# A change to a kernel

A Trainium2 kernel in Tile for eight cores. Each change is traced through the code before it is run; then its result is given, and at the end why.

## The inputs

From the reference program:

~~~python
D_MODEL = 2048
BATCH = 1
SEQ = 256
DEPTH = 1
HEAD_DIM = 128
N_HEADS_TOTAL = D_MODEL // HEAD_DIM
NA_HEADS = N_HEADS_TOTAL // 2
GQA_HEADS = N_HEADS_TOTAL - NA_HEADS
GQA_KV_HEADS = max(1, GQA_HEADS // 4)
NA_WIDTH = NA_HEADS * HEAD_DIM
GQA_WIDTH = GQA_HEADS * HEAD_DIM
GQA_KV_WIDTH = GQA_KV_HEADS * HEAD_DIM
MIX_WIDTH = NA_WIDTH + GQA_WIDTH
IN_PROJ_WIDTH = 3 * NA_WIDTH + GQA_WIDTH + 2 * GQA_KV_WIDTH
GRID_W = 64
NA_KH_MAX = 8
NA_KW = 16
Q_BLOCK = 128
ROPE_THETA = 10000.0
D_FF = ((8 * D_MODEL // 3) + 255) // 256 * 256
CONV_W = 3
EPS = 1e-6
kernel_name = "hybrid_natten_gqa_convffn_encoder"
_drawn_inputs = setup_float32
def setup_float32(seed: int = 0) -> dict:
    key = jax.random.key(0)
    ks = jax.random.split(key, 16)
    f32 = jnp.float32
    def nrm(k, shape, scale):
        return jax.random.normal(k, shape, f32) * scale
    def gain(k, shape):
        return 1.0 + 0.02 * jax.random.normal(k, shape, f32)
    return {
        "x": jax.random.normal(ks[0], (BATCH, SEQ, D_MODEL), f32),
        "ln1_g": gain(ks[1], (DEPTH, D_MODEL)),
        "w_in": nrm(ks[2], (DEPTH, D_MODEL, IN_PROJ_WIDTH), D_MODEL ** -0.5),
        "na_rpb": nrm(ks[3], (DEPTH, NA_HEADS, 2 * NA_KH_MAX - 1, 2 * NA_KW - 1), 0.1),
        "q_norm_g": gain(ks[4], (DEPTH, HEAD_DIM)),
        "k_norm_g": gain(ks[5], (DEPTH, HEAD_DIM)),
        "na_out_g": gain(ks[6], (DEPTH, NA_WIDTH)),
        "gqa_out_g": gain(ks[7], (DEPTH, GQA_WIDTH)),
        "w_out": nrm(ks[8], (DEPTH, MIX_WIDTH, D_MODEL), MIX_WIDTH ** -0.5),
        "ln2_g": gain(ks[9], (DEPTH, D_MODEL)),
        "w_up": nrm(ks[10], (DEPTH, D_MODEL, 2 * D_FF), D_MODEL ** -0.5),
        "conv_w": nrm(ks[11], (DEPTH, CONV_W, 2 * D_FF), CONV_W ** -0.5),
        "conv_b": nrm(ks[12], (DEPTH, 2 * D_FF), 0.02),
        "w_down": nrm(ks[13], (DEPTH, D_FF, D_MODEL), D_FF ** -0.5),
        "final_g": gain(ks[14], (D_MODEL,)),
    }
def setup_float32(seed=0):
    import zlib
    import numpy as np
    out = dict(_drawn_inputs(seed))
    spreads = {}
    factors = {'q_norm_g': 5.338,
     'k_norm_g': 4.671,
     'na_out_g': 5.085,
     'gqa_out_g': 5.213,
     'ln2_g': 4.785,
     'conv_b': 5.165,
     'final_g': 2.792}
    for name, (base, spread) in spreads.items():
        noise = np.random.default_rng([zlib.crc32(name.encode()), seed]).standard_normal(out[name].shape)
        drawn = base * np.exp(spread * noise) if base else spread * noise
        out[name] = __import__('jax').numpy.asarray(drawn.astype(out[name].dtype))
    for name, factor in factors.items():
        out[name] = (out[name] * factor).astype(out[name].dtype)
    return out
def setup_inputs():
    return {k: jnp.asarray(v).astype(jnp.bfloat16) for k, v in setup_float32(0).items()}
~~~

## The kernel

This version passes the check below.

~~~python
import numpy as np
import ml_dtypes
from concourse import bass, mybir
from concourse.libnrt import PhysicalAddress, get_dma_mask_from_physical, logical_to_physical_core_id
AF = mybir.ActivationFunctionType
ALU = mybir.AluOpType
AX = mybir.AxisListType
BF = mybir.dt.bfloat16
FH = mybir.dt.float16
F32 = mybir.dt.float32
ET = mybir.EngineType
ALL8 = ("core_a", "core_b", "hbm")
COL8 = ("hbm", "core_a", "core_b")
D = 2048
EPS = 1e-6
SC = float(128 ** -0.5)
def input_shard_spec():
    return {
        "x": (None, None, "hbm"),
        "ln1_g": (None, "hbm"),
        "w_in": (None, "hbm", None),
        "na_rpb": (None, ALL8, None, None),
        "na_out_g": (None, ALL8),
        "gqa_out_g": (None, ALL8),
        "w_out": (None, None, COL8),
        "ln2_g": (None, COL8),
        "w_down": (None, None, COL8),
        "final_g": (COL8,),
    }
def _tables():
    t = np.arange(256)
    row, col = (t // 64).astype(np.float32), (t % 64).astype(np.float32)
    inv = 1.0 / (np.float32(10000.0) ** (np.arange(0, 64, 2, dtype=np.float32) / 64))
    ang = np.concatenate([row[:, None] * inv[None], col[:, None] * inv[None]], -1)
    cos, sin = np.cos(ang), np.sin(ang)
    cs = np.stack([cos, sin], 1).reshape(2, 128, 2, 64).transpose(1, 0, 2, 3).reshape(128, 256)
    c = np.arange(64)
    st = np.clip(c - 8, 0, 48)
    inside = (c[None] >= st[:, None]) & (c[None] < st[:, None] + 16)
    mask = np.where(inside, 0.0, -1.0).astype(np.float32)
    mask = np.concatenate([mask[::-1], mask[::-1]], 0)
    flip = np.kron(np.eye(2), np.eye(64)[::-1])
    return [np.ascontiguousarray(a.astype(np.float16)) for a in (cs, np.concatenate([mask, flip], 1))]
def kernel(tc, ins, outs):
    nc = tc.nc
    out = outs[0]
    PE, DV, AC, GP, SP = nc.tensor, nc.vector, nc.scalar, nc.gpsimd, nc.sync
    ident_d = nc.inline_tensor(np.eye(128, dtype=ml_dtypes.bfloat16), name="ident_c")
    tab_d, tab2_d = [nc.inline_tensor(a, name=f"tab_c{i}") for i, a in enumerate(_tables())]
    scr = nc.dram_tensor("rpb_scr", [15, 128], BF)
    with (
        tc.sbuf_pool(name="sb", bufs=1) as sb,
        tc.sbuf_pool(name="wk", bufs=2) as wk,
        tc.psum_pool(name="ps", bufs=1) as ps,
    ):
        def T(shape, dt, name, tag=None):
            return sb.tile(shape, dt, name=name, tag=tag or name)
        def acc(shape, dt=F32, bufs=5):
            return ps.tile(shape, dt, name="acc", tag="acc", bufs=bufs)
        def tpt(shape, dt=BF):
            return ps.tile(shape, dt, name="tp", tag="tp", bufs=2)
        ctx = tc.manual_schedule(engines={ET.PE, ET.Activation, ET.DVE, ET.Pool})
        ctx.__enter__()
        wz = T([128, 256], BF, "wz")
        DV.memset(wz[:], 0.0)
        wm = ps.tile([128, 256], F32, name="wm", tag="wm", bufs=1)
        def warm(n):
            for _ in range(n):
                PE.matmul(wm[:], wz[:, 0:128], wz[:], start=True, stop=True)
        warm(18)
        xf = T([128, 2, 1024], BF, "xf")
        xv = ins["x"][0].rearrange("(t p) c -> p t c", p=128)
        ident = T([128, 128], BF, "ident")
        GP.dma_start(out=ident[:], in_=ident_d[:])
        tv = T([12, 128], BF, "tv")
        GP.dma_start(out=tv[0:8, :], in_=ins["ln1_g"][0].rearrange("(k p) -> k p", p=128))
        for e, t in ((SP, 0), (AC, 1)):
            e.dma_start(out=xf[:, t], in_=xv[:, t])
        AC.preload_act_table_set("natural_log_exp_and_others")
        pid = nc.sync.partition_id()
        pid_a = nc.scalar.partition_id()
        pid_v = nc.vector.partition_id()
        eps = T([128, 1], F32, "eps")
        DV.memset(eps[:], EPS)
        ones_b = T([128, 1], BF, "ones_b")
        DV.memset(ones_b[:], 1.0 / 1024)
        ones_f = T([128, 128], F32, "ones_f")
        DV.memset(ones_f[:], 1.0)
        win = T([128, 8, 1280], BF, "win", "big")
        wi = ins["w_in"][0].rearrange("(k p) c -> p k c", p=128)
        pr = pid // 2
        kv = pid // 4
        CH = ((0, 3), (3, 3), (6, 2))
        def load_in(c, w, ks, src):
            SP.dma_start(out=win[:, ks, c:c + w], in_=wi[:, ks, bass.ds(src, w)])
        tab = T([128, 256], FH, "tab")
        tab2 = T([128, 192], FH, "tab2")
        for k0, kn in CH:
            ks = slice(k0, k0 + kn)
            load_in(1024, 256, ks, pr * 256 + 3072)
            for i in range(2):
                load_in(768 + i * 128, 128, ks, kv * 128 + 4096 + i * 256)
        for i in range(2):
            for k0, kn in CH:
                load_in(i * 256, 256, slice(k0, k0 + kn), pr * 256 + i * 1024)
            if i == 0:
                SP.dma_start(out=tab[:], in_=tab_d[:])
        rp = T([15, 128], BF, "rp")
        GP.memset(rp[:], 0.0)
        GP.dma_start(out=rp[:, 48:79], in_=ins["na_rpb"][0, 0])
        GP.dma_start(out=tv[8:10, :], in_=ins["ln2_g"][0].rearrange("(k p) -> k p", p=128))
        GP.dma_start(out=tv[10:11, :], in_=ins["na_out_g"][:, :])
        GP.dma_start(out=tv[11:12, :], in_=ins["gqa_out_g"][:, :])
        identf = T([128, 128], F32, "identf")
        GP.tensor_copy(identf[:], ident[:])
        gqk = T([128, 2, 128], BF, "gqk")
        braw = T([128, 2, 4, 64], BF, "braw")
        identh = T([128, 128], FH, "identh")
        flip = T([128, 128], BF, "flip")
        mask = T([128, 64], F32, "mask")
        bias = T([128, 2, 4, 64], BF, "bias")
        gqf = T([128, 2, 128], F32, "gqf")
        gqn = T([128, 2, 128], F32, "gqn")
        Ct = T([128, 2, 2, 128], FH, "Ct")
        St = T([128, 2, 2, 128], FH, "St")
        def tables0():
            GP.dma_start(out=scr[:, :], in_=rp[:])
            GP.dma_start(out=gqk[:, 0, :], in_=ins["q_norm_g"][0:1, :].broadcast_to([128, 128]))
            GP.dma_start(out=gqk[:, 1, :], in_=ins["k_norm_g"][0:1, :].broadcast_to([128, 128]))
            GP.tensor_copy(identh[:], ident[:])
            GP.tensor_scalar(out=gqf[:, 0], in0=gqk[:, 0], scalar1=SC, scalar2=None, op0=ALU.mult)
            GP.tensor_copy(gqf[:, 1], gqk[:, 1])
        def bloads():
            SP.dma_start(out=tab2[:], in_=tab2_d[:])
            for qb in range(2):
                for r in range(2):
                    src = bass.AP(tensor=scr, offset=(7 - 2 * qb - r) * 128, ap=[[1, 64], [128, 4], [1, 64]])
                    SP.dma_start(out=braw[64 * r:64 * r + 64, qb], in_=src)
        def tables():
            cst = tab[:].rearrange("p (t a c) -> p t a c", t=2, a=2)
            gv_ = gqf[:].rearrange("p q (i two) -> p q i two", two=2)
            gn_ = gqn[:].rearrange("p q (i two) -> p q i two", two=2)
            GP.tensor_scalar(out=gqn[:], in0=gqf[:], scalar1=-1.0, scalar2=None, op0=ALU.mult)
            for t in range(2):
                sv = St[:, t].rearrange("p q (i two) -> p q i two", two=2)
                cv = Ct[:, t].rearrange("p q (i two) -> p q i two", two=2)
                for e in range(2):
                    GP.tensor_tensor(out=cv[:, :, :, e], in0=cst[:, t, 0].unsqueeze(1).broadcast_to([128, 2, 64]), in1=gv_[:, :, :, e], op=ALU.mult)
                    GP.tensor_tensor(out=sv[:, :, :, e], in0=cst[:, t, 1].unsqueeze(1).broadcast_to([128, 2, 64]), in1=(gv_ if e else gn_)[:, :, :, 1 - e], op=ALU.mult)
        def btables():
            GP.tensor_copy(flip[:], tab2[:, 64:192])
            GP.tensor_scalar(out=mask[:], in0=tab2[:, 0:64], scalar1=1e30, scalar2=None, op0=ALU.mult)
            GP.tensor_tensor(out=bias[:].rearrange("p a b c -> p (a b) c"), in0=braw[:].rearrange("p a b c -> p (a b) c"),
                             in1=mask[:].unsqueeze(1).broadcast_to([128, 8, 64]), op=ALU.add)
        wout = T([128, 16, 256], BF, "wout")
        wo = ins["w_out"][0].rearrange("(k p) c -> p k c", p=128)
        wup = T([128, 16, 1408], BF, "wup")
        wtl = T([128, 16, 128], BF, "wtl")
        wu = ins["w_up"][0].rearrange("(k p) c -> p k c", p=128)
        cw = T([8, 704], BF, "cw")
        cwi, cbi = ins["conv_w"][0], ins["conv_b"]
        fg = T([128, 256], BF, "fg")
        small = []
        for h in range(2):
            small.append((cw[h * 4:h * 4 + 3, :], cwi[:, bass.ds(pid * 704 + h * 5632, 704)]))
            small.append((cw[h * 4 + 3:h * 4 + 4, :], cbi[0:1, bass.ds(pid * 704 + h * 5632, 704)]))
        def load_up(part, pairs):
            c0, cn = ((0, 384), (384, 320))[part]
            for k2 in pairs:
                for h in range(2):
                    SP.dma_start(out=wup[:, 2 * k2:2 * k2 + 2, h * 704 + c0:h * 704 + c0 + cn], in_=wu[:, 2 * k2:2 * k2 + 2, bass.ds(pid * 704 + h * 5632 + c0, cn)])
        rs = T([128, 2], F32, "rs")
        rqk = T([128, 2, 256], FH, "rqk")
        rgg = T([128, 2, 384], FH, "rgg")
        rvv = T([128, 2, 128], FH, "rvv")
        e_na = T([128, 8, 256], FH, "e_na")
        e_gq = T([128, 2, 8, 128], FH, "e_gq")
        e_sn = T([128, 8, 2], F32, "e_sn")
        e_sg = T([128, 8, 2], F32, "e_sg")
        e_x = T([128, 2, 2, 8, 128], BF, "e_x")
        e_s2 = T([128, 8, 2], F32, "e_s2")
        e_gv = [T([128, 8, 256], BF, f"e_gv{j}") for j in range(6)]
        e_o = [T([128, 8, 256], BF, f"e_o{t}") for t in range(2)]
        e_s3 = [T([128, 8, 1], F32, f"e_s3{t}") for t in range(2)]
        gv = [T([128, 256], BF, f"gv{j}") for j in range(6)]
        G8 = [list(range(8))]
        shared = [gv[5], rs, rqk, rgg, rvv, e_na, e_gq, e_sn, e_sg, e_x, e_s2, *e_gv, *e_o, *e_s3]
        with tc.collective(replica_groups=G8, sems=25, shared_outs=[t[:] for t in shared]) as cc:
            sems = list(cc.sems)
            def bcast(dst, src, s, pat="R p f -> S p R f"):
                return cc.remote_dma_broadcast_einops(dst, src, remote_sem=s, repeat=pat)
            def psend(dst, src):
                s = sems.pop(0)
                for arm in tc.SwitchCoreId([ET.Pool], n=128):
                    p = logical_to_physical_core_id(arm.logical ^ 1, 0, trn_type="TRN2")
                    pa = PhysicalAddress.from_phys(p)
                    cc.remote_dma(dst, src, remote_sem=s, pid=pa.pnc, routing_id=pa.rid,
                                  dma_engine_mask=get_dma_mask_from_physical(arm.pa.phys, p))
                cc.wait_inc(s, 16, acquire=[dst])
            def rstd(dst, mean):
                AC.activation(out=dst, in_=mean, func=AF.Ln, bias=eps[:])
                AC.activation(out=dst, in_=dst, func=AF.Exp, scale=-0.5)
            vec = T([128, 12], F32, "vec")
            tvp = tpt([128, 12])
            PE.transpose(tvp[:, 0:8], tv[0:8, :], ident[0:8, 0:8])
            DV.tensor_copy(vec[:, 0:8], tvp[:, 0:8])
            hT = T([128, 8, 256], FH, "hT")
            ssq1 = T([128, 2], F32, "ssq1")
            junk = T([128, 2, 1024], BF, "junk")
            for t in range(2):
                AC.activation(out=junk[:, t], in_=xf[:, t], func=AF.Square, scale=D ** -0.5, accum_out=ssq1[:, t:t + 1])
            psend(rs[:], ssq1[:])
            tables0()
            bloads()
            tables()
            def htrans(k2):
                tp = tpt([128, 2, 256])
                for kk in range(2):
                    k = 2 * k2 + kk
                    for t in range(2):
                        PE.transpose(tp[:, kk, t * 128:(t + 1) * 128], xf[:, t, k * 128:(k + 1) * 128], ident[:])
                for kk in range(2):
                    k = 2 * k2 + kk
                    if kk and k2 > 1:
                        AC.activation(out=hT[:, k], in_=tp[:, kk], func=AF.Copy, scale=vec[:, k:k + 1])
                    else:
                        DV.tensor_scalar(out=hT[:, k], in0=tp[:, kk], scalar1=vec[:, k:k + 1], scalar2=None, op0=ALU.mult)
            G = [acc([128, 512]) for _ in range(2)]
            Qa, Ka, VN = [acc([128, 2, 256]) for _ in range(3)]
            def proj_g(ks, ts=(0, 1)):
                for k in ks:
                    for t in ts:
                        PE.matmul(G[t][:], hT[:, k, t * 128:(t + 1) * 128], win[:, k, 768:1280], start=k == 0, stop=k == 7)
            def proj_v(ks):
                for k in ks:
                    for t in range(2):
                        PE.matmul(VN[:, t], hT[:, k, t * 128:(t + 1) * 128], win[:, k, 512:768], start=k == 0 and t == 0, stop=k == 7 and t == 1)
            def proj_qk(i, ks):
                A = (Qa, Ka)[i]
                for k in ks:
                    for hh in range(2):
                        c0 = i * 256 + hh * 128
                        PE.matmul(A[:, hh], win[:, k, c0:c0 + 128], hT[:, k], start=k == 0 and hh == 0, stop=k == 7 and hh == 1)
            htrans(0)
            warm(1)
            htrans(1)
            warm(1)
            proj_g(range(3))
            htrans(2)
            warm(1)
            htrans(3)
            ssa = T([128, 2], F32, "ssa")
            DV.tensor_tensor(out=ssa[:], in0=rs[:], in1=ssq1[:], op=ALU.add)
            r1 = T([128, 2], F32, "r1")
            rstd(r1[:], ssa[:])
            def rowcast(r, name):
                dg = T([128, 2, 128], F32, name + "d", "dg")
                for t in range(2):
                    DV.tensor_scalar(out=dg[:, t], in0=identf[:], scalar1=r[:, t:t + 1], scalar2=None, op0=ALU.mult)
                rbp = tpt([128, 256], F32)
                PE.matmul(rbp[:], ones_f[:], dg[:].rearrange("p t f -> p (t f)"), start=True, stop=True)
                rb = T([128, 256], F32, name)
                DV.tensor_copy(rb[:], rbp[:])
                return rb
            proj_g(range(3, 6))
            tvp = tpt([128, 12])
            PE.transpose(tvp[:], tv[:], ident[0:12, 0:12])
            vec2 = T([128, 12], F32, "vec2")
            DV.tensor_copy(vec2[:], tvp[:])
            for t in range(2):
                proj_g(range(6, 8), (t,))
            s_g = T([128, 2, 3, 128], FH, "s_g")
            o_g = T([128, 2, 128], FH, "o_g")
            s_v = T([128, 2, 128], FH, "s_v")
            o_v = T([128, 2, 128], FH, "o_v")
            o_qk = T([128, 2, 256], FH, "o_qk")
            s_qk = T([128, 2, 256], FH, "s_qk")
            ha, hv = pid_a % 2, pid_v % 2
            def evac(t, o, i):
                if t == 0:
                    AC.activation(out=o, in_=i, func=AF.Copy, scale=r1[:, 0:1])
                else:
                    DV.tensor_scalar(out=o, in0=i, scalar1=r1[:, 1:2], scalar2=None, op0=ALU.mult)
            for t in range(2):
                evac(t, s_g[:, t, 0:2].rearrange("p a c -> p (a c)"), G[t][:, 0:256])
                evac(t, s_g[:, t, 2], G[t][:, bass.ds((1 - (ha, hv)[t]) * 128 + 256, 128)])
            psend(rgg[:], s_g[:].rearrange("p t a c -> p t (a c)"))
            for t in range(2):
                evac(t, o_g[:, t], G[t][:, bass.ds((ha, hv)[t] * 128 + 256, 128)])
            DV.tensor_copy(win[:, 0:8:4, 512], s_g[:, :, 2, 0])
            for k0 in (0, 4):
                load_in(512, 256, slice(k0, k0 + 4), pr * 256 + 2048)
            DV.tensor_copy(wout[:, 0:16:2, 0], s_g[:, 1, 2, 0:8])
            for k0 in (8, 10, 12, 14, 0, 2, 4, 6):
                SP.dma_start(out=wout[:, k0:k0 + 2], in_=wo[:, k0:k0 + 2])
            xo = T([128, 2, 256], BF, "xo")
            DV.tensor_copy(xo[:, :, 0], s_g[:, :, 2, 0])
            SP.dma_start(out=xo[:], in_=xv[:, :, bass.ds(pr * 256, 256)])
            for o, i in small:
                SP.dma_start(out=o, in_=i)
            proj_qk(0, range(4))
            r1b = rowcast(r1, "r1b")
            proj_qk(0, range(4, 8))
            proj_qk(1, range(8))
            qk_flat = [A[:].rearrange("p h c -> p (h c)") for A in (Qa, Ka)]
            def part_qk(i):
                DV.scalar_tensor_tensor(out=s_qk[:, i], in0=qk_flat[i][:, bass.ds((1 - hv) * 256, 256)], scalar=SC if i == 0 else 1.0, in1=r1b[:], op0=ALU.mult, op1=ALU.mult)
            def own_qk(i):
                DV.scalar_tensor_tensor(out=o_qk[:, i], in0=qk_flat[i][:, bass.ds(hv * 256, 256)], scalar=SC if i == 0 else 1.0, in1=r1b[:], op0=ALU.mult, op1=ALU.mult)
            def send_v():
                for t in range(2):
                    AC.activation(out=s_v[:, t], in_=VN[:, t, bass.ds((1 - ha) * 128, 128)], func=AF.Copy, scale=r1[:, t:t + 1])
                psend(rvv[:], s_v[:])
                for t in range(2):
                    AC.activation(out=o_v[:, t], in_=VN[:, t, bass.ds(ha * 128, 128)], func=AF.Copy, scale=r1[:, t:t + 1])
                DV.tensor_copy(wup[:, 0, 0:1408:704], s_v[:, 1, 0:2])
                load_up(0, range(3))
            rg4 = rgg[:].rearrange("p t (a c) -> p t a c", a=3)
            xg = T([128, 2, 2, 128], FH, "xg")
            vs = T([128, 2, 2, 128], FH, "vs")
            sq_j = T([128, 128], BF, "sq_j")
            ssg = T([128, 2, 2], F32, "ssg")
            rg = T([128, 2, 2], F32, "rg")
            m1 = T([128, 2, 2, 128], FH, "m1")
            m2 = T([128, 2, 2, 128], FH, "m2")
            gr = T([128, 2, 2, 128], FH, "gr")
            grk = T([128, 2, 128], FH, "grk")
            qkT = [T([128, 2, 256], FH, f"qkT{g}") for g in range(2)]
            e_a, e_sa = (e_na, e_gq), (e_sn, e_sg)
            nm = [[T([128, 1], F32, f"nm{g}{qb}") for qb in range(2)] for g in range(2)]
            sm = [[T([128, 1], F32, f"sm{g}{qb}") for qb in range(2)] for g in range(2)]
            P = [[T([128, 256], FH, f"P{g}{qb}") for qb in range(2)] for g in range(2)]
            PT = [[T([128, 256], FH, f"PT{g}{kb}") for kb in range(2)] for g in range(2)]
            S = [[None] * 2 for g in range(2)]
            O = [None] * 2
            om = [T([128, 256], FH, f"om{g}") for g in range(2)]
            ssl = [T([128, 2], F32, f"ssl{g}") for g in range(2)]
            s1 = [sems.pop(0) for _ in range(3)]
            def gtrans(q):
                tp = tpt([128, 256], FH)
                for t in range(2):
                    PE.transpose(tp[:, t * 128:(t + 1) * 128], (grk[:, t] if q else gr[:, t, 0]), identh[:])
                return tp
            def scores(g):
                for qb in range(2):
                    S[g][qb] = acc([128, 256])
                    PE.matmul(S[g][qb][:], qkT[g][:, 0, qb * 128:(qb + 1) * 128], qkT[g][:, 1], start=True, stop=g == 1)
                    if g == 0:
                        PE.matmul(S[g][qb][:], flip[:], bias[:, qb].rearrange("p a b -> p (a b)"), start=False, stop=True)
            def smax(g, qb):
                DV.tensor_reduce(out=nm[g][qb][:], in_=S[g][qb][:], axis=AX.X, op=ALU.max, negate=True)
                if g:
                    DV.tensor_tensor(out=nm[g][qb][:], in0=nm[g][qb][:], in1=rg[:, 0, qb:qb + 1], op=ALU.mult)
            def sexp(g, qb):
                AC.activation(out=P[g][qb][:], in_=S[g][qb][:], func=AF.Exp, bias=nm[g][qb][:], scale=rg[:, 0, qb:qb + 1] if g else 1.0, accum_out=sm[g][qb][:])
            def snorm(g):
                for qb in range(2):
                    DV.reciprocal(out=sm[g][qb][:], in_=sm[g][qb][:])
                for qb in range(2):
                    DV.tensor_scalar(out=P[g][qb][:], in0=P[g][qb][:], scalar1=sm[g][qb][:], scalar2=None, op0=ALU.mult)
            def ptrans(g):
                for kb in range(2):
                    pt = tpt([128, 256], FH)
                    for qb in range(2):
                        PE.transpose(pt[:, qb * 128:(qb + 1) * 128], P[g][qb][:, kb * 128:(kb + 1) * 128], identh[:])
                    if kb:
                        AC.activation(out=PT[g][kb][:], in_=pt[:], func=AF.Copy)
                    else:
                        DV.tensor_copy(PT[g][kb][:], pt[:])
            def pv(g):
                O[g] = acc([128, 256])
                for kb in range(2):
                    PE.matmul(O[g][:], vs[:, g, kb], PT[g][kb][:], start=kb == 0, stop=kb == 1)
            def osend(g):
                if g:
                    for t in range(2):
                        DV.tensor_scalar(out=om[1][:, t * 128:(t + 1) * 128], in0=O[1][:, t * 128:(t + 1) * 128], scalar1=vec2[:, 11:12], scalar2=None, op0=ALU.mult)
                        cc.wait_inc(s1[t], bcast(e_gq[:, t], om[1][:, t * 128:(t + 1) * 128], s1[t]), acquire=[e_gq[:, t]])
                else:
                    DV.tensor_scalar(out=om[0][:], in0=O[0][:], scalar1=vec2[:, 10:11], scalar2=None, op0=ALU.mult)
                    cc.wait_inc(s1[2], bcast(e_na[:], om[0][:], s1[2]), acquire=[e_na[:]])
            def ossq(g):
                sq = T([128, 256], BF, f"sq{g}")
                AC.activation(out=sq[:], in_=O[g][:], func=AF.Square)
                return sq
            def ssend(g, sq):
                ssp = acc([128, 2])
                for t in range(2):
                    PE.matmul(ssp[:, t:t + 1], sq[:, t * 128:(t + 1) * 128], ones_b[:], start=True, stop=True)
                AC.activation(out=ssl[g][:], in_=ssp[:], func=AF.Copy)
                ss = sems.pop(0)
                cc.wait_inc(ss, bcast(e_sa[g][:], ssl[g][:], ss), acquire=[e_sa[g][:]])
            part_qk(0)
            DV.tensor_tensor(out=xg[:, :, 1], in0=s_g[:, :, 0], in1=rg4[:, :, 0], op=ALU.add)
            DV.tensor_tensor(out=xg[:, :, 0], in0=o_g[:], in1=rg4[:, :, 2], op=ALU.add)
            for q in (1, 0):
                for t in range(2):
                    AC.activation(out=sq_j[:], in_=xg[:, t, q], func=AF.Square, scale=SC, accum_out=ssg[:, q, t:t + 1])
                rstd(rg[:, q], ssg[:, q])
            xgp = xg[:].rearrange("p a b (i two) -> p (a b) i two", two=2)
            stp = St[:].rearrange("p a b (i two) -> p (a b) i two", two=2)
            m2p = m2[:].rearrange("p a b (i two) -> p (a b) i two", two=2)
            GP.tensor_tensor(out=m2p[:, :, :, 1], in0=xgp[:, :, :, 0], in1=stp[:, :, :, 1], op=ALU.mult)
            DV.tensor_tensor(out=m1[:], in0=xg[:], in1=Ct[:], op=ALU.mult)
            DV.tensor_tensor(out=m2p[:, :, :, 0], in0=xgp[:, :, :, 1], in1=stp[:, :, :, 0], op=ALU.mult)
            DV.tensor_tensor(out=gr[:], in0=m1[:], in1=m2[:], op=ALU.add)
            for t in range(2):
                DV.tensor_scalar(out=grk[:, t], in0=gr[:, t, 1], scalar1=rg[:, 1, t:t + 1], scalar2=None, op0=ALU.mult)
            GP.tensor_tensor(out=vs[:, 1], in0=s_g[:, :, 1], in1=rg4[:, :, 1], op=ALU.add)
            part_qk(1)
            psend(rqk[:], s_qk[:])
            btables()
            own_qk(0)
            own_qk(1)
            for q in (1, 0):
                tq = gtrans(q)
                AC.activation(out=qkT[1][:, q], in_=tq[:], func=AF.Copy)
            proj_v(range(4))
            scores(1)
            proj_v(range(4, 8))
            for qb in range(2):
                DV.tensor_reduce(out=nm[1][qb][:], in_=S[1][qb][:], axis=AX.X, op=ALU.max, negate=True)
            for qb in range(2):
                DV.tensor_tensor(out=nm[1][qb][:], in0=nm[1][qb][:], in1=rg[:, 0, qb:qb + 1], op=ALU.mult)
            send_v()
            DV.tensor_tensor(out=qkT[0][:], in0=o_qk[:], in1=rqk[:], op=ALU.add)
            for qb in range(2):
                sexp(1, qb)
            warm(4)
            scores(0)
            snorm(1)
            smax(0, 0)
            sexp(0, 0)
            smax(0, 1)
            sexp(0, 1)
            DV.tensor_tensor(out=vs[:, 0], in0=o_v[:], in1=rvv[:], op=ALU.add)
            ptrans(1)
            warm(2)
            pv(1)
            snorm(0)
            osend(1)
            ptrans(0)
            warm(2)
            pv(0)
            q1 = ossq(1)
            osend(0)
            DV.tensor_copy(wup[:, 6:14, 0:1408:704], om[0][:, 0:16].rearrange("p (k h) -> p k h", h=2))
            load_up(0, range(3, 7))
            q0 = ossq(0)
            ssend(1, q1)
            warm(6)
            ssend(0, q0)
            ro = [T([128, 2], F32, f"ro{g}") for g in range(2)]
            def orstd(g):
                sst = T([128, 2], F32, f"sst{g}")
                DV.tensor_reduce(out=sst[:], in_=e_sa[g][:].rearrange("p r f -> p f r"), axis=AX.X, op=ALU.add)
                rstd(ro[g][:], sst[:])
            xm = T([128, 2, 256], F32, "xm")
            s2l = T([128, 2], F32, "s2l")
            Pn = [acc([128, 256]) for _ in range(2)]
            Pg = [acc([128, 256]) for _ in range(2)]
            t1 = [T([128, 256], F32, f"t1{t}") for t in range(2)]
            orstd(1)
            orstd(0)
            for t in range(2):
                for k in range(8):
                    PE.matmul(Pg[t][:], e_gq[:, t, k], wout[:, 8 + k], start=k == 0, stop=k == 7)
                DV.scalar_tensor_tensor(out=t1[t][:], in0=Pg[t][:], scalar=ro[1][:, t:t + 1], in1=xo[:, t], op0=ALU.mult, op1=ALU.add)
            sx = [[sems.pop(0) for _ in range(2)] for _ in range(2)]
            xmb = [T([128, 256], BF, f"xmb{t}") for t in range(2)]
            xT = [T([128, 2, 128], BF, f"xT{t}") for t in range(2)]
            def outg(t, ks):
                for k in ks:
                    PE.matmul(Pn[t][:], e_na[:, k, t * 128:(t + 1) * 128], wout[:, k], start=k == 0, stop=k == 7)
            def send_x(t):
                for c in range(2):
                    tp = tpt([128, 128])
                    PE.transpose(tp[:], xmb[t][:, c * 128:(c + 1) * 128], ident[:])
                    if c == 0:
                        AC.activation(out=xT[t][:, 0], in_=tp[:], func=AF.Copy, scale=vec2[:, 8:9])
                    else:
                        DV.tensor_scalar(out=xT[t][:, 1], in0=tp[:], scalar1=vec2[:, 9:10], scalar2=None, op0=ALU.mult)
                    cc.wait_inc(sx[t][c], bcast(e_x[:, t, c], xT[t][:, c], sx[t][c]), acquire=[e_x[:, t, c]])
            outg(0, range(8))
            outg(1, range(5))
            for t in range(2):
                DV.scalar_tensor_tensor(out=xmb[t][:], in0=Pn[t][:], scalar=ro[0][:, t:t + 1], in1=t1[t][:], op0=ALU.mult, op1=ALU.add)
                if t == 0:
                    send_x(0)
                    outg(1, range(5, 8))
            warm(3)
            send_x(1)
            for h in range(2):
                GP.tensor_copy(wup[:, 14:16, h * 704], xT[1][:, h, 0:2])
            load_up(0, (7,))
            load_up(1, range(8))
            wdn = T([128, 8, 6, 256], BF, "wdn", "big")
            GP.tensor_copy(wdn[:, :, :, 0].rearrange("p r j -> p (r j)"), xT[1][:].rearrange("p c f -> p (c f)")[:, 0:48])
            wd = ins["w_down"][0].rearrange("(r c) n -> c r n", c=704)
            for j in range(5):
                for r in range(0, 8, 2):
                    SP.dma_start(out=wdn[:, r:r + 2, j, :], in_=wd[j * 128:(j + 1) * 128, r:r + 2])
            SP.dma_start(out=fg[:], in_=ins["final_g"][:].unsqueeze(0).broadcast_to([128, 256]))
            for h in range(2):
                SP.dma_start(out=wdn[h * 64:h * 64 + 64, 0:4, 5, :], in_=wd[640:704, h::2])
            for t in range(2):
                DV.scalar_tensor_tensor(out=xm[:, t], in0=Pn[t][:], scalar=ro[0][:, t:t + 1], in1=t1[t][:], op0=ALU.mult, op1=ALU.add)
                AC.activation(out=junk[:, t, 0:256], in_=xm[:, t], func=AF.Square, scale=D ** -0.5, accum_out=s2l[:, t:t + 1])
            xlo = [T([128, 256], BF, f"xlo{t}") for t in range(2)]
            ss2 = sems.pop(0)
            cc.wait_inc(ss2, bcast(e_s2[:], s2l[:], ss2), acquire=[e_s2[:]])
            for t in range(2):
                DV.tensor_tensor(out=xlo[t][:], in0=xm[:, t], in1=xmb[t][:], op=ALU.subtract)
            for ks in (slice(0, 10), slice(10, 16)):
                for h in range(2):
                    GP.tensor_copy(wtl[:, ks, h * 64:h * 64 + 64], wup[:, ks, h * 704 + 640:h * 704 + 704])
            cwp = tpt([128, 7, 8])
            for j in range(5):
                PE.transpose(cwp[:, j], cw[:, j * 128:(j + 1) * 128], ident[0:8, 0:8])
            PE.transpose(cwp[0:64, 5], cw[:, 640:704], ident[0:8, 0:8])
            PE.transpose(cwp[:, 6], cw[:, 576:704], ident[0:8, 0:8])
            cvw = T([128, 6, 8], F32, "cvw")
            DV.tensor_copy(cvw[:, 0:5], cwp[:, 0:5])
            DV.tensor_copy(cvw[0:64, 5, 0:4], cwp[0:64, 5, 0:4])
            DV.tensor_copy(cvw[64:128, 5, 0:4], cwp[64:128, 6, 4:8])
            warm(8)
            s2 = T([128, 2], F32, "s2")
            DV.tensor_reduce(out=s2[:], in_=e_s2[:].rearrange("p r f -> p f r"), axis=AX.X, op=ALU.add)
            r2 = T([128, 2], F32, "r2")
            rstd(r2[:], s2[:])
            AC.preload_act_table_set("silu_and_others")
            tg = [[T([128, 258], BF, f"tg{i}{h}") for h in range(2)] for i in range(2)]
            for z in tg[0] + tg[1]:
                DV.memset(z[:], 0.0)
            def up(js, ks):
                for k in ks:
                    q = k // 2
                    for j in js:
                        for h in range(2 if j < 5 else 1):
                            l = wup[:, k, h * 704 + j * 128:h * 704 + (j + 1) * 128] if j < 5 else wtl[:, k]
                            PE.matmul(U[j][:, h], l, e_x[:, :, k % 2, (q % 4) * 2 + q // 4], start=k == 0 and h == 0, stop=k == 15 and (h == 1 or j == 5))
            zy = [None] * 6
            def conv_a(j):
                nh = 2 if j < 5 else 1
                z = tg[{5: 0, 4: 1}.get(j, j % 2)]
                y = [wk.tile([128, 256], BF, name=f"y{h}") for h in range(nh)]
                w = [[cvw[:, j, h * 4 + q:h * 4 + q + 1] for q in range(4)] for h in range(nh)]
                for h in range(nh):
                    DV.tensor_tensor(out=z[h][:, 1:257], in0=U[j][:, h], in1=r2b[:], op=ALU.mult)
                    AC.activation(out=y[h][:], in_=z[h][:, 1:257], func=AF.Identity, scale=w[h][1], bias=w[h][3])
                zy[j] = (z, y, w)
            def conv_b(j):
                nh = 2 if j < 5 else 1
                z, y, w = zy[j]
                x0 = [wk.tile([128, 256], BF, name=f"x{h}") for h in range(nh)]
                for h in range(nh):
                    AC.activation(out=x0[h][:], in_=z[h][:, 0:256], func=AF.Copy, scale=w[h][0])
                    DV.scalar_tensor_tensor(out=y[h][:], in0=z[h][:, 2:258], scalar=w[h][2], in1=y[h][:], op0=ALU.mult, op1=ALU.add)
                for h in range(nh):
                    DV.tensor_tensor(out=y[h][:], in0=y[h][:], in1=x0[h][:], op=ALU.add)
                s = wk.tile([128, 256], BF, name="s")
                if j < 5:
                    AC.activation(out=s[:], in_=y[0][:], func=AF.Silu)
                    DV.tensor_tensor(out=gv[j][:], in0=s[:], in1=y[1][:], op=ALU.mult)
                else:
                    AC.activation(out=s[64:128], in_=y[0][0:64], func=AF.Silu)
                    DV.tensor_tensor(out=g5o[64:128], in0=s[64:128], in1=y[0][64:128], op=ALU.mult)
                    psend(gv[5][0:64], g5o[64:128])
                    GP.tensor_copy(gv[5][64:128], g5o[64:128])
                sj = sems.pop(0)
                cc.wait_inc(sj, bcast(e_gv[j][:], gv[j][:], sj), acquire=[e_gv[j][:]])
            g5o = T([128, 256], BF, "g5o")
            U = [None] * 6
            NH = 14
            for i, j in enumerate((0, 1, 2, 3, 5, 4)):
                U[j] = acc([128, 2, 256])
                if j == 0:
                    for t in range(2):
                        for k in [*range(0, NH, 2), *range(1, NH, 2)]:
                            q = k // 2
                            for h in range(2):
                                PE.matmul(U[j][:, h, t * 128:(t + 1) * 128], wup[:, k, h * 704 + j * 128:h * 704 + (j + 1) * 128], e_x[:, t, k % 2, (q % 4) * 2 + q // 4], start=k == 0 and h == 0 and t == 0, stop=False)
                    up((j,), range(NH, 16))
                    r2b = rowcast(r2, "r2b")
                else:
                    up((j,), range(16))
                conv_a(j)
                conv_b(j)
            AC.preload_act_table_set("natural_log_exp_and_others")
            Dp = [acc([128, 256]) for _ in range(2)]
            def down(t, js, stop=False):
                for j in js:
                    for r in range(8 if j < 5 else 4):
                        rr = r if j < 5 else 2 * r + 1
                        PE.matmul(Dp[t][:], e_gv[j][:, rr, t * 128:(t + 1) * 128], wdn[:, r, j], start=False, stop=stop and j == js[-1] and r == (7 if j < 5 else 3))
            for t in range(2):
                PE.matmul(Dp[t][:], ident[:], xmb[t][:], start=True, stop=False)
                PE.matmul(Dp[t][:], ident[:], xlo[t][:], start=False, stop=False)
            down(0, (0, 1, 2, 3, 5))
            down(1, (0, 1))
            down(0, (4,), True)
            down(1, (2, 3, 5, 4), True)
            og = [T([128, 256], BF, f"og{t}") for t in range(2)]
            r3 = [T([128, 1], F32, f"r3{t}") for t in range(2)]
            for t in range(2):
                s3l = T([128, 1], F32, f"s3l{t}")
                DV.tensor_tensor(out=og[t][:], in0=Dp[t][:], in1=fg[:], op=ALU.mult)
                AC.activation(out=junk[:, t, 256:512], in_=Dp[t][:], func=AF.Square, scale=D ** -0.5, accum_out=s3l[:])
                ss = sems.pop(0)
                cc.wait_inc(ss, bcast(e_s3[t][:], s3l[:], ss), acquire=[e_s3[t][:]])
                ss = sems.pop(0)
                cc.wait_inc(ss, bcast(e_o[t][:], og[t][:], ss), acquire=[e_o[t][:]])
                if t == 0:
                    s3 = T([128, 1], F32, f"s3{t}")
                    DV.tensor_reduce(out=s3[:], in_=e_s3[t][:].rearrange("p r f -> p f r"), axis=AX.X, op=ALU.add)
                    rstd(r3[t][:], s3[:])
            for t in range(2):
                if t == 1:
                    s3 = T([128, 1], F32, f"s3{t}")
                    DV.tensor_reduce(out=s3[:], in_=e_s3[t][:].rearrange("p r f -> p f r"), axis=AX.X, op=ALU.add)
                    rstd(r3[t][:], s3[:])
                of = [T([128, 4, 256], BF, f"of{t}{h}", (("hT", "xf"), ("m1", "m2"))[t][h]) for h in range(2)]
                src = e_o[t][:].rearrange("p (q h) f -> p h q f", h=2)
                DV.tensor_scalar(out=of[0][:], in0=src[:, 0], scalar1=r3[t][:], scalar2=None, op0=ALU.mult)
                AC.activation(out=of[1][:, 2:4], in_=src[:, 1, 2:4], func=AF.Copy, scale=r3[t][:])
                DV.tensor_scalar(out=of[1][:, 0:2], in0=src[:, 1, 0:2], scalar1=r3[t][:], scalar2=None, op0=ALU.mult)
                for h in range(2):
                    SP.dma_start(out=out[0, t * 128:(t + 1) * 128, h * 1024:(h + 1) * 1024], in_=of[h][:].rearrange("p q f -> p (q f)"))
        ctx.__exit__(None, None, None)
~~~

## The check

Each version is built for the chip and then run in the instruction-level simulator with its race detector on. The run must end, and the outputs must be finite and agree with the reference within bounds. A version can fail by a data race, a semaphore race, a deadlock, NaN or inf, wrong values, a read of memory that it has not written, or a refusal by the build. The simulator fills memory that was never written with NaN and refuses most reads of bytes that still belong to an earlier tile. Tile gives a tile its slot at its first write; tiles of one tag take their slots in the order in which the code first writes them, while other ready work may be reordered; a deadlock over slots is found when the kernel is built.

## Change 1, to the kernel above

~~~diff
--- before.py
+++ after.py
@@ -33,7 +33,7 @@
     inv = 1.0 / (np.float32(10000.0) ** (np.arange(0, 64, 2, dtype=np.float32) / 64))
     ang = np.concatenate([row[:, None] * inv[None], col[:, None] * inv[None]], -1)
     cos, sin = np.cos(ang), np.sin(ang)
-    cs = np.stack([cos, sin], 1).reshape(2, 128, 2, 64).transpose(1, 0, 2, 3).reshape(128, 256)
+    cs = np.stack([cos, sin, -sin], 1).reshape(2, 128, 3, 64).transpose(1, 0, 2, 3).reshape(128, 384)
     c = np.arange(64)
     st = np.clip(c - 8, 0, 48)
     inside = (c[None] >= st[:, None]) & (c[None] < st[:, None] + 16)
@@ -67,7 +67,7 @@
         def warm(n):
             for _ in range(n):
                 PE.matmul(wm[:], wz[:, 0:128], wz[:], start=True, stop=True)
-        warm(18)
+        warm(15)
         xf = T([128, 2, 1024], BF, "xf")
         xv = ins["x"][0].rearrange("(t p) c -> p t c", p=128)
         ident = T([128, 128], BF, "ident")
@@ -86,6 +86,8 @@
         DV.memset(ones_b[:], 1.0 / 1024)
         ones_f = T([128, 128], F32, "ones_f")
         DV.memset(ones_f[:], 1.0)
+        lsc = T([128, 1], F32, "lsc")
+        DV.memset(lsc[:], float(np.log(SC)))
         win = T([128, 8, 1280], BF, "win", "big")
         wi = ins["w_in"][0].rearrange("(k p) c -> p k c", p=128)
         pr = pid // 2
@@ -93,60 +95,59 @@
         CH = ((0, 3), (3, 3), (6, 2))
         def load_in(c, w, ks, src):
             SP.dma_start(out=win[:, ks, c:c + w], in_=wi[:, ks, bass.ds(src, w)])
-        tab = T([128, 256], FH, "tab")
+        tab = T([128, 384], FH, "tab")
         tab2 = T([128, 192], FH, "tab2")
         for k0, kn in CH:
             ks = slice(k0, k0 + kn)
             load_in(1024, 256, ks, pr * 256 + 3072)
             for i in range(2):
                 load_in(768 + i * 128, 128, ks, kv * 128 + 4096 + i * 256)
+            if k0 == 3:
+                SP.dma_start(out=tab[:], in_=tab_d[:])
         for i in range(2):
             for k0, kn in CH:
                 load_in(i * 256, 256, slice(k0, k0 + kn), pr * 256 + i * 1024)
-            if i == 0:
-                SP.dma_start(out=tab[:], in_=tab_d[:])
+        gq1 = T([1, 256], BF, "gq1")
+        GP.dma_start(out=gq1[:, 0:128], in_=ins["q_norm_g"][0:1, :])
+        GP.dma_start(out=gq1[:, 128:256], in_=ins["k_norm_g"][0:1, :])
+        ones_r = T([1, 128], BF, "ones_r")
+        DV.memset(ones_r[:], 1.0)
         rp = T([15, 128], BF, "rp")
-        GP.memset(rp[:], 0.0)
-        GP.dma_start(out=rp[:, 48:79], in_=ins["na_rpb"][0, 0])
-        GP.dma_start(out=tv[8:10, :], in_=ins["ln2_g"][0].rearrange("(k p) -> k p", p=128))
-        GP.dma_start(out=tv[10:11, :], in_=ins["na_out_g"][:, :])
-        GP.dma_start(out=tv[11:12, :], in_=ins["gqa_out_g"][:, :])
         identf = T([128, 128], F32, "identf")
-        GP.tensor_copy(identf[:], ident[:])
-        gqk = T([128, 2, 128], BF, "gqk")
         braw = T([128, 2, 4, 64], BF, "braw")
         identh = T([128, 128], FH, "identh")
         flip = T([128, 128], BF, "flip")
         mask = T([128, 64], F32, "mask")
         bias = T([128, 2, 4, 64], BF, "bias")
-        gqf = T([128, 2, 128], F32, "gqf")
-        gqn = T([128, 2, 128], F32, "gqn")
+        gqf = T([128, 2, 128], BF, "gqf")
         Ct = T([128, 2, 2, 128], FH, "Ct")
         St = T([128, 2, 2, 128], FH, "St")
-        def tables0():
-            GP.dma_start(out=scr[:, :], in_=rp[:])
-            GP.dma_start(out=gqk[:, 0, :], in_=ins["q_norm_g"][0:1, :].broadcast_to([128, 128]))
-            GP.dma_start(out=gqk[:, 1, :], in_=ins["k_norm_g"][0:1, :].broadcast_to([128, 128]))
-            GP.tensor_copy(identh[:], ident[:])
-            GP.tensor_scalar(out=gqf[:, 0], in0=gqk[:, 0], scalar1=SC, scalar2=None, op0=ALU.mult)
-            GP.tensor_copy(gqf[:, 1], gqk[:, 1])
-        def bloads():
+        def gloads():
+            GP.memset(rp[:], 0.0)
+            GP.dma_start(out=rp[:, 48:79], in_=ins["na_rpb"][0, 0])
+            GP.dma_start(out=tv[8:10, :], in_=ins["ln2_g"][0].rearrange("(k p) -> k p", p=128))
+            GP.dma_start(out=tv[10:11, :], in_=ins["na_out_g"][:, :])
+            GP.dma_start(out=tv[11:12, :], in_=ins["gqa_out_g"][:, :])
+        def bloads(gate):
+            DV.tensor_copy(tab2[:, 0:1], gate)
+            DV.tensor_copy(braw[:, :, :, 0], gate.unsqueeze(2).broadcast_to([128, 2, 4]))
             SP.dma_start(out=tab2[:], in_=tab2_d[:])
             for qb in range(2):
                 for r in range(2):
                     src = bass.AP(tensor=scr, offset=(7 - 2 * qb - r) * 128, ap=[[1, 64], [128, 4], [1, 64]])
                     SP.dma_start(out=braw[64 * r:64 * r + 64, qb], in_=src)
-        def tables():
-            cst = tab[:].rearrange("p (t a c) -> p t a c", t=2, a=2)
-            gv_ = gqf[:].rearrange("p q (i two) -> p q i two", two=2)
-            gn_ = gqn[:].rearrange("p q (i two) -> p q i two", two=2)
-            GP.tensor_scalar(out=gqn[:], in0=gqf[:], scalar1=-1.0, scalar2=None, op0=ALU.mult)
-            for t in range(2):
-                sv = St[:, t].rearrange("p q (i two) -> p q i two", two=2)
+        cst = tab[:].rearrange("p (t a c) -> p t a c", t=2, a=3)
+        gv_ = gqf[:].rearrange("p q (i two) -> p q i two", two=2)
+        def ctable():
+            for t in range(2):
                 cv = Ct[:, t].rearrange("p q (i two) -> p q i two", two=2)
                 for e in range(2):
                     GP.tensor_tensor(out=cv[:, :, :, e], in0=cst[:, t, 0].unsqueeze(1).broadcast_to([128, 2, 64]), in1=gv_[:, :, :, e], op=ALU.mult)
-                    GP.tensor_tensor(out=sv[:, :, :, e], in0=cst[:, t, 1].unsqueeze(1).broadcast_to([128, 2, 64]), in1=(gv_ if e else gn_)[:, :, :, 1 - e], op=ALU.mult)
+        def stable():
+            for t in range(2):
+                sv = St[:, t].rearrange("p q (i two) -> p q i two", two=2)
+                for e in range(2):
+                    DV.tensor_tensor(out=sv[:, :, :, e], in0=cst[:, t, 2 - e].unsqueeze(1).broadcast_to([128, 2, 64]), in1=gv_[:, :, :, 1 - e], op=ALU.mult)
         def btables():
             GP.tensor_copy(flip[:], tab2[:, 64:192])
             GP.tensor_scalar(out=mask[:], in0=tab2[:, 0:64], scalar1=1e30, scalar2=None, op0=ALU.mult)
@@ -209,10 +210,11 @@
             junk = T([128, 2, 1024], BF, "junk")
             for t in range(2):
                 AC.activation(out=junk[:, t], in_=xf[:, t], func=AF.Square, scale=D ** -0.5, accum_out=ssq1[:, t:t + 1])
+            GP.tensor_copy(identf[:], ident[:])
+            GP.tensor_copy(identh[:], ident[:])
             psend(rs[:], ssq1[:])
-            tables0()
-            bloads()
-            tables()
+            gloads()
+            GP.dma_start(out=scr[:, :], in_=rp[:])
             def htrans(k2):
                 tp = tpt([128, 2, 256])
                 for kk in range(2):
@@ -221,12 +223,13 @@
                         PE.transpose(tp[:, kk, t * 128:(t + 1) * 128], xf[:, t, k * 128:(k + 1) * 128], ident[:])
                 for kk in range(2):
                     k = 2 * k2 + kk
-                    if kk and k2 > 1:
+                    if k2 % 2:
                         AC.activation(out=hT[:, k], in_=tp[:, kk], func=AF.Copy, scale=vec[:, k:k + 1])
                     else:
                         DV.tensor_scalar(out=hT[:, k], in0=tp[:, kk], scalar1=vec[:, k:k + 1], scalar2=None, op0=ALU.mult)
+            gps = acc([128, 256])
             G = [acc([128, 512]) for _ in range(2)]
-            Qa, Ka, VN = [acc([128, 2, 256]) for _ in range(3)]
+            Qa, Ka = [acc([128, 2, 256]) for _ in range(2)]
             def proj_g(ks, ts=(0, 1)):
                 for k in ks:
                     for t in ts:
@@ -242,33 +245,45 @@
                         c0 = i * 256 + hh * 128
                         PE.matmul(A[:, hh], win[:, k, c0:c0 + 128], hT[:, k], start=k == 0 and hh == 0, stop=k == 7 and hh == 1)
             htrans(0)
-            warm(1)
             htrans(1)
             warm(1)
-            proj_g(range(3))
+            proj_g((0,))
+            PE.matmul(gps[:], ones_r[:], gq1[:], start=True, stop=True)
             htrans(2)
-            warm(1)
+            AC.activation(out=gqf[:].rearrange("p a c -> p (a c)"), in_=gps[:], func=AF.Copy)
+            proj_g((1,))
+            VN = acc([128, 2, 256])
             htrans(3)
+            proj_g((2, 3))
             ssa = T([128, 2], F32, "ssa")
             DV.tensor_tensor(out=ssa[:], in0=rs[:], in1=ssq1[:], op=ALU.add)
             r1 = T([128, 2], F32, "r1")
             rstd(r1[:], ssa[:])
-            def rowcast(r, name):
+            def rowdiag(r, name):
                 dg = T([128, 2, 128], F32, name + "d", "dg")
                 for t in range(2):
                     DV.tensor_scalar(out=dg[:, t], in0=identf[:], scalar1=r[:, t:t + 1], scalar2=None, op0=ALU.mult)
+                return dg
+            def rowmm(dg):
                 rbp = tpt([128, 256], F32)
                 PE.matmul(rbp[:], ones_f[:], dg[:].rearrange("p t f -> p (t f)"), start=True, stop=True)
+                return rbp
+            def rowcast(r, name):
+                rbp = rowmm(rowdiag(r, name))
                 rb = T([128, 256], F32, name)
                 DV.tensor_copy(rb[:], rbp[:])
                 return rb
-            proj_g(range(3, 6))
+            ctable()
+            stable()
+            proj_g(range(4, 6))
             tvp = tpt([128, 12])
             PE.transpose(tvp[:], tv[:], ident[0:12, 0:12])
             vec2 = T([128, 12], F32, "vec2")
             DV.tensor_copy(vec2[:], tvp[:])
+            r1d = rowdiag(r1, "r1b")
             for t in range(2):
                 proj_g(range(6, 8), (t,))
+            r1p = rowmm(r1d)
             s_g = T([128, 2, 3, 128], FH, "s_g")
             o_g = T([128, 2, 128], FH, "o_g")
             s_v = T([128, 2, 128], FH, "s_v")
@@ -290,17 +305,18 @@
             DV.tensor_copy(win[:, 0:8:4, 512], s_g[:, :, 2, 0])
             for k0 in (0, 4):
                 load_in(512, 256, slice(k0, k0 + 4), pr * 256 + 2048)
+            bloads(s_g[:, 1, 2, 0:1])
             DV.tensor_copy(wout[:, 0:16:2, 0], s_g[:, 1, 2, 0:8])
             for k0 in (8, 10, 12, 14, 0, 2, 4, 6):
                 SP.dma_start(out=wout[:, k0:k0 + 2], in_=wo[:, k0:k0 + 2])
             xo = T([128, 2, 256], BF, "xo")
             DV.tensor_copy(xo[:, :, 0], s_g[:, :, 2, 0])
+            r1b = T([128, 256], F32, "r1b")
+            DV.tensor_copy(r1b[:], r1p[:])
             SP.dma_start(out=xo[:], in_=xv[:, :, bass.ds(pr * 256, 256)])
             for o, i in small:
                 SP.dma_start(out=o, in_=i)
-            proj_qk(0, range(4))
-            r1b = rowcast(r1, "r1b")
-            proj_qk(0, range(4, 8))
+            proj_qk(0, range(8))
             proj_qk(1, range(8))
             qk_flat = [A[:].rearrange("p h c -> p (h c)") for A in (Qa, Ka)]
             def part_qk(i):
@@ -311,10 +327,11 @@
                 for t in range(2):
                     AC.activation(out=s_v[:, t], in_=VN[:, t, bass.ds((1 - ha) * 128, 128)], func=AF.Copy, scale=r1[:, t:t + 1])
                 psend(rvv[:], s_v[:])
+                DV.tensor_copy(wup[:, 0, 0:1408:704], s_v[:, 1, 0:2])
+                load_up(0, range(3))
+            def own_v():
                 for t in range(2):
                     AC.activation(out=o_v[:, t], in_=VN[:, t, bass.ds(ha * 128, 128)], func=AF.Copy, scale=r1[:, t:t + 1])
-                DV.tensor_copy(wup[:, 0, 0:1408:704], s_v[:, 1, 0:2])
-                load_up(0, range(3))
             rg4 = rgg[:].rearrange("p t (a c) -> p t a c", a=3)
             xg = T([128, 2, 2, 128], FH, "xg")
             vs = T([128, 2, 2, 128], FH, "vs")
@@ -356,7 +373,6 @@
             def snorm(g):
                 for qb in range(2):
                     DV.reciprocal(out=sm[g][qb][:], in_=sm[g][qb][:])
-                for qb in range(2):
                     DV.tensor_scalar(out=P[g][qb][:], in0=P[g][qb][:], scalar1=sm[g][qb][:], scalar2=None, op0=ALU.mult)
             def ptrans(g):
                 for kb in range(2):
@@ -390,13 +406,16 @@
                 AC.activation(out=ssl[g][:], in_=ssp[:], func=AF.Copy)
                 ss = sems.pop(0)
                 cc.wait_inc(ss, bcast(e_sa[g][:], ssl[g][:], ss), acquire=[e_sa[g][:]])
-            part_qk(0)
             DV.tensor_tensor(out=xg[:, :, 1], in0=s_g[:, :, 0], in1=rg4[:, :, 0], op=ALU.add)
             DV.tensor_tensor(out=xg[:, :, 0], in0=o_g[:], in1=rg4[:, :, 2], op=ALU.add)
             for q in (1, 0):
                 for t in range(2):
                     AC.activation(out=sq_j[:], in_=xg[:, t, q], func=AF.Square, scale=SC, accum_out=ssg[:, q, t:t + 1])
-                rstd(rg[:, q], ssg[:, q])
+                AC.activation(out=rg[:, q], in_=ssg[:, q], func=AF.Ln, bias=eps[:])
+                if q:
+                    AC.activation(out=rg[:, q], in_=rg[:, q], func=AF.Exp, scale=-0.5)
+                else:
+                    AC.activation(out=rg[:, q], in_=rg[:, q], func=AF.Exp, scale=-0.5, bias=lsc[:])
             xgp = xg[:].rearrange("p a b (i two) -> p (a b) i two", two=2)
             stp = St[:].rearrange("p a b (i two) -> p (a b) i two", two=2)
             m2p = m2[:].rearrange("p a b (i two) -> p (a b) i two", two=2)
@@ -407,6 +426,7 @@
             for t in range(2):
                 DV.tensor_scalar(out=grk[:, t], in0=gr[:, t, 1], scalar1=rg[:, 1, t:t + 1], scalar2=None, op0=ALU.mult)
             GP.tensor_tensor(out=vs[:, 1], in0=s_g[:, :, 1], in1=rg4[:, :, 1], op=ALU.add)
+            part_qk(0)
             part_qk(1)
             psend(rqk[:], s_qk[:])
             btables()
@@ -422,22 +442,24 @@
                 DV.tensor_reduce(out=nm[1][qb][:], in_=S[1][qb][:], axis=AX.X, op=ALU.max, negate=True)
             for qb in range(2):
                 DV.tensor_tensor(out=nm[1][qb][:], in0=nm[1][qb][:], in1=rg[:, 0, qb:qb + 1], op=ALU.mult)
+            sexp(1, 0)
             send_v()
+            sexp(1, 1)
+            own_v()
             DV.tensor_tensor(out=qkT[0][:], in0=o_qk[:], in1=rqk[:], op=ALU.add)
-            for qb in range(2):
-                sexp(1, qb)
             warm(4)
             scores(0)
+            warm(6)
             snorm(1)
             smax(0, 0)
             sexp(0, 0)
             smax(0, 1)
             sexp(0, 1)
-            DV.tensor_tensor(out=vs[:, 0], in0=o_v[:], in1=rvv[:], op=ALU.add)
             ptrans(1)
             warm(2)
             pv(1)
             snorm(0)
+            GP.tensor_tensor(out=vs[:, 0], in0=o_v[:], in1=rvv[:], op=ALU.add)
             osend(1)
             ptrans(0)
             warm(2)
~~~

### Trace

1. The diff, hunk by hunk.
- `_tables`: `cs` gains a `-sin` plane, 256 to 384 columns.
- `warm(18)` becomes `warm(15)`; `wm` bank only.
- New `lsc` [128,1] F32.
- `tab` widens and its load moves into the `CH` loop. New `gq1`, `ones_r`. `gqk` and `gqn` go; `gqf` becomes BF. `tables0`/`tables` become `gloads`, `ctable` (Pool), `stable` (DVE). `bloads` gains gate writes into `tab2` and `braw`.
- `identf`/`identh` copies, `gloads` and the `scr` write sit around `psend(rs…)`.
- `htrans` splits engines by `k2 % 2`. New PSUM tile `gps`, tag `acc`; `VN` allocated later.
- `rowcast` split into `rowdiag` and `rowmm`; `r1p` is held in tag `tp`.
- `send_v` split, `snorm` loops merged, `part_qk(0)` moved, the q `rstd` gets bias `lsc`, `sexp(1, ·)` interleaved, the `vs[:, 0]` add moves to Pool.

2. Table layout. `np.stack([cos, sin, -sin], 1)` is (256,3,64); reshape (2,128,3,64), transpose to (128,2,3,64), flatten to 384. `cst` splits it with `t=2, a=3`, so c=64. In `stable`, e=0 takes plane 2 (-sin) times `gv_[..., 1]`, where the old code took sin times the negated odd gain. e=1 takes plane 1 (sin) times `gv_[..., 0]`, as before. The values agree for both t.

3. Gains. `gq1` [1,256] is written in two halves by Pool DMAs. The matmul has K=1, `ones_r` [1,128] stationary, `gq1` moving, N=256, with `start=True, stop=True`. Each output row is the gain row. Both operands begin at partition 0, and `DV.memset(ones_r[:], 1.0)` fills the stationary one. ScalarE copies PSUM to `gqf`, SBUF BF, exact since the gains are bf16. `ctable` and `stable` are called after that copy in the code, so their read follows a traced write.

4. Is SC lost? The old `gqf[:, 0]` carried SC; the new one does not. `rg[:, 0]` is now exp(-0.5·ln(mean+eps)+ln SC) = SC·rstd. It is read at `nm` (multiply) and as the `scale` of `sexp(1, qb)`, the two places that scale q scores. The k branch, q=1, keeps plain rstd and feeds `grk`. Thus the score is unchanged. Could fp16 `gr` overflow without SC? xg is of order 1 and the q gain about 5.3, so values stay in the tens, far below 65504. The scores go to fp32 PSUM. `lsc` is memset on all 128 partitions before use.

5. PSUM slots. Tag `acc` has five, `tp` two, `wm` one: eight banks, unchanged. First writes in order: `proj_g((0,))` writes G0, G1; then gps, Qa, Ka; then VN as the sixth. Allocation order lists gps first, but the slot comes with the first write. VN needs one release: gps is released by its single copy on ScalarE, long before `proj_v(range(4))`, and G0/G1 are read out by the evacs before as well. S[1][0], S[1][1] take slots freed by the G evacuation; S[0] pair takes Qa/Ka, released by `own_qk`, which DVE reaches before the `qkT[0]` add that `scores(0)` needs. O[1] needs one of S[1] or VN. `own_v` stands on ScalarE before `sexp(0, 0)`, and needs only r1 and VN. No release lies behind its own waiter. Afterwards the sequence runs as before with one extra tile ahead; at most Pg and Pn, four tiles, are live together.

6. Accumulation groups. G: k runs 0, 1, (2,3), 4–5, then 6–7 per t; start only at k=0, stop at 7, eight terms each. The PSUM page of the Trainium skill says a `first_mm` clears bits over its whole bank; gps sits in another bank than G, so its `start=True` cannot disturb G. `warm` writes only `wm`. proj_qk now runs 0–7 in one call, same flags.

7. `r1p`. `rowdiag(r1, …)` on DVE needs `identf` (Pool copy, before `psend(rs…)`) and r1. `rowmm` takes a `tp` slot after the second `tvp`. Its reader `DV.tensor_copy(r1b[:], r1p[:])` comes before the next `tp` write in `gtrans`. That DVE copy sits behind evacs that need only G, r1 and the partition id, so gtrans is not starved. r1b is then written before `part_qk(0)`, which moved later still. Tag `dg` is reused by r2 much later.

8. Pool queue order: identf, identh, psend(rs), gloads, scr write, ctable, psend(rgg), m2 half, vs[:,1], psend(rqk), btables, psend(rvv), vs[:,0], osend(1). Can PE stall a peer? The second `tvp` needs tv rows 8–11, loaded in `gloads` after psend(rs), so rs has left first. ssa waits for the peer's rs, which needs the peer's ssq1. `vs[:, 0]` waits for the peer's rvv, whose send precedes the same add on the peer and depends on s_v only. osend(1) stands behind it, yet nothing before psend(rvv) needs osend(1). The graph is acyclic.

9. Gate in `bloads`. `s_g[:, 1, 2, 0:1]` is [128,1], written by the t=1 evac on DVE. `gate.unsqueeze(2)` is [128,1,1], broadcast to [128,2,4], matching `braw[:, :, :, 0]`. The DMAs then overwrite all of tab2 and, over r=0,1 and qb=0,1, all of braw; tracked as write after write. The scr read follows the scr write in trace order, and rp is memset and then partly filled before it. `btables()` comes after `bloads`, so it reads loaded data.

10. `htrans`: k2=1,3 on ScalarE, 0,2 on DVE; k=0..7 are each written once, with `vec` ready before. ScalarE order: k=2,3, gqf, k=6,7, r1. PE order is htrans(1), proj 0, gps, htrans(2), proj 1, htrans(3); every step needs only earlier ones, and two `tp` slots turn over alternately.

11. Operand rules. Pool's new op `vs[:, 0]` reads o_v and rvv, both SBUF, so the ban on Pool in PSUM is not touched. `stable` has two SBUF inputs at partition 0, so no quadrant mismatch. `snorm` per qb gives the same values. Semaphore pops keep their number, and every core runs the same order. SBUF shrinks, since gqk and gqn leave and gqf halves.

12. `send_v`/`own_v`: s_v and o_v read VN after all `proj_v`, opposite halves. `wup` gate and `load_up(0, range(3))` still follow s_v. `sexp(1, 1)` between them writes only P and sm. rvv's reader stands after the psend that carries its wait.

13. Weighing. No fault was found. The riskiest new access is VN's first write, sixth on a five-slot tag; the line that closes it is the copy of `gps` into `gqf`, which frees a bank early. Next comes the SC folding, closed by `bias=lsc[:]`. The forecast is a pass, with some doubt left for an unseen builder rule on the new shapes.

Verdict before the run: it passes the check (chance of passing: 87 in 100).

### Result

The version passed the check.

## Why change 1 passed

A near version read memory that it had not written, or went out of bounds:

~~~text
concourse.bass_interp.WorkerFailure: Worker process crashed during simulation: 7 (exit code 1)
Worker 7 raised RuntimeError: Attempt to read data for sbuf tensor gqf_176 (id: 26) accessed memory that's uninitialized
~~~

From that version to this one:

~~~diff
--- before.py
+++ after.py
@@ -216,5 +216,4 @@
             gloads()
             GP.dma_start(out=scr[:, :], in_=rp[:])
-            ctable()
             def htrans(k2):
                 tp = tpt([128, 2, 256])
@@ -275,4 +274,5 @@
                 DV.tensor_copy(rb[:], rbp[:])
                 return rb
+            ctable()
             stable()
             proj_g(range(4, 6))
~~~

The change builds `gqf` late: `PE.matmul(gps[:], ones_r[:], gq1[:], start=True, stop=True)` forms the gain rows in PSUM, and `AC.activation(out=gqf[:]...)` after `htrans(2)` is their only writer. `ctable()` reads them through `gv_`, a view of `gqf`. It is a plain Python call, so its Pool instructions are traced where the call stands. A read traced before any write of a tile has no writer to wait for; a later write can only be ordered after it.

In this version `ctable()` stands beside `stable()`, after `htrans(3)` and the `rstd(r1[:], ssa[:])` call, so both table builders follow the ScalarE copy and wait for it.

The near version calls `ctable()` directly after `GP.dma_start(out=scr[:, :], in_=rp[:])`, ahead of the matmul and the copy. The message names `gqf_176` as uninitialized, and the only lines that differ are the place of that call. The message does not print the reading instruction; it is likely the first Pool multiply in `ctable`.

The rule comes from the checker's message and the code order. The old kernel was protected because `tables0()` filled `gqf` before `tables()` read it.

On a chip. No chip run of this version is shown, and a pass in the simulator leaves that open.

The trace in hindsight. The forecast was right. Step 3 decided the place the near version breaks: "called after that copy in the code" is true of both builders. Step 13 ranked the sixth `acc` tile and the SC folding as riskiest and did not name this read again, though step 3 had closed it.

Recounted: eight terms per G group, VN sixth on five slots, 384 table columns, and k=2,3,6,7 on ScalarE all hold. In step 5 "at most Pg and Pn, four tiles" was not derived: six U tiles share the same five slots later. Step 7 leaves out the gate copies standing before the `r1b` copy; they read only `s_g`, so its conclusion stands.

The pass settles the SC and Pool-order doubts for the simulator only; the slot doubt was settled when the kernel was built.

To carry over. When a change moves the write of a table's source to a later engine step, find every helper call that reads it and check that the call itself, not the helper's definition, stands after the new writer.
